# A change to a kernel

A Trainium2 kernel in Tile. Each change is traced through the code before it is run; then its result is given, and at the end why.

## The inputs

From the reference program:

~~~python
D_MODEL = 1024
BATCH = 1
SEQ = 256
DEPTH = 1
D_MIX = D_MODEL
HEAD_DIM = 64
NSA_HEADS = 8
NSA_KV_HEADS = 2
NSA_WIDTH = NSA_HEADS * HEAD_DIM
KV_W = NSA_KV_HEADS * HEAD_DIM
CONV_GROUPS = 8
CONV_WIDTH = D_MIX - NSA_WIDTH
CONV_K = 3
CMP_BLK = 32
CMP_STRIDE = 16
SEL_BLK = 64
SEL_TOPN = 8
WINDOW = 512
Q_BLK = 64
FORCE_SCORE = 1e4
REL_BUCKETS = 32
REL_MAX_DIST = 128
PEER_HEADS = 8
PEER_NKEYS = 128
PEER_EXPERTS = PEER_NKEYS * PEER_NKEYS
PEER_QDIM = 128
PEER_TOPK = 16
PEER_CHUNK = 128
EPS = 1e-6
IN_SIZES = (NSA_WIDTH, KV_W, KV_W, KV_W, KV_W, KV_W, KV_W, NSA_HEADS * 3,
            CONV_WIDTH, CONV_WIDTH, CONV_WIDTH)
IN_COLS = sum(IN_SIZES)
SPLIT_POINTS = tuple(int(v) for v in np.cumsum(IN_SIZES)[:-1])
kernel_name = 'hybrid_nsa_shortconv_peer'
_drawn_inputs = setup_inputs
def setup_inputs(seed: int = 0) -> dict:
    key = jax.random.key(seed)
    ks = jax.random.split(key, 24)
    L, D, dh = DEPTH, D_MODEL, HEAD_DIM
    def nrm(k, shape, s):
        return jax.random.normal(k, shape, jnp.float32) * s
    def gain(k, shape):
        return 1.0 + 0.05 * jax.random.normal(k, shape, jnp.float32)
    return {
        'x': nrm(ks[0], (BATCH, SEQ, D), 1.0),
        'c': nrm(ks[1], (BATCH, D), 1.0),
        'ln_mix_g': gain(ks[2], (L, D)),
        'ln_ffn_g': gain(ks[3], (L, D)),
        'w_mod': nrm(ks[4], (L, D, 6 * D), 0.5 * D ** -0.5),
        'b_mod': nrm(ks[5], (L, 6 * D), 0.02),
        'w_in': nrm(ks[6], (L, D, IN_COLS), D ** -0.5),
        'cmp_pe_k': nrm(ks[7], (L, CMP_BLK, dh), 0.1),
        'cmp_pe_v': nrm(ks[8], (L, CMP_BLK, dh), 0.1),
        'cmp_wk1': nrm(ks[9], (L, CMP_BLK * dh, dh), (CMP_BLK * dh) ** -0.5),
        'cmp_wk2': nrm(ks[10], (L, dh, dh), dh ** -0.5),
        'cmp_wv1': nrm(ks[11], (L, CMP_BLK * dh, dh), (CMP_BLK * dh) ** -0.5),
        'cmp_wv2': nrm(ks[12], (L, dh, dh), dh ** -0.5),
        'conv_w': nrm(ks[13], (L, CONV_K, 1, CONV_WIDTH), CONV_K ** -0.5),
        'norm_attn_g': gain(ks[14], (L, NSA_WIDTH)),
        'norm_conv_g': gain(ks[15], (L, CONV_WIDTH)),
        'w_out': nrm(ks[16], (L, D_MIX, D), D_MIX ** -0.5),
        'peer_wq': nrm(ks[17], (L, D, PEER_HEADS * PEER_QDIM), D ** -0.5),
        'peer_keys': nrm(ks[18], (L, PEER_HEADS, 2, PEER_NKEYS, PEER_QDIM // 2), (PEER_QDIM // 2) ** -0.5),
        'peer_u': nrm(ks[19], (L, PEER_EXPERTS, D), D ** -0.5),
        'peer_v': nrm(ks[20], (L, PEER_EXPERTS, D), PEER_HEADS ** -0.5),
        'rel_table': nrm(ks[21], (REL_BUCKETS, NSA_HEADS), 0.5),
        'ln_final_g': gain(ks[22], (D,)),
    }
def setup_inputs(seed=0):
    import zlib
    import numpy as np
    out = dict(_drawn_inputs(seed))
    spreads = {}
    factors = {'ln_ffn_g': 4.015,
     'cmp_pe_k': 8.0,
     'cmp_pe_v': 3.886,
     'norm_attn_g': 4.927,
     'norm_conv_g': 4.572}
    for name, (base, spread) in spreads.items():
        noise = np.random.default_rng([zlib.crc32(name.encode()), seed]).standard_normal(out[name].shape)
        drawn = base * np.exp(spread * noise) if base else spread * noise
        out[name] = __import__('jax').numpy.asarray(drawn.astype(out[name].dtype))
    for name, factor in factors.items():
        out[name] = (out[name] * factor).astype(out[name].dtype)
    return out
~~~

## The kernel

This version passes the check below. Parts that the changes do not touch are left out, as marked.

~~~python
import math
from contextlib import ExitStack
from itertools import chain, zip_longest
import numpy as np
import concourse.bass as bass
import concourse.tile as tile
from concourse import mybir
from concourse.masks import make_identity
F32 = mybir.dt.float32
F32R = mybir.dt.float32r
F16 = mybir.dt.float16
I32 = mybir.dt.int32
U32 = mybir.dt.uint32
AF = mybir.ActivationFunctionType
OP = mybir.AluOpType
AX = mybir.AxisListType.X
PSUM = bass.MemoryType.PSUM
DRAM = bass.MemoryType.DRAM
T = 256
D = 1024
KT_ = 8
H = 8
NE = 128
XA = 74
EPS = 1e-6
NEG = -1e30
FREE = 1.3
GSC = 2.0 ** 15
(V_C, V_G1, V_G2, V_SH1, V_SC1, V_SH2, V_SC2) = range(0, 56, 8)
V_GA, V_GC, V_CW = 56, 60, 64
NVEC = 76
def layer(nc, tc, d, dbg=None):
    V, S, G, E, Q = nc.vector, nc.scalar, nc.gpsimd, nc.tensor, nc.sync
    es = ExitStack()
    def pool(name, bufs=1, space=None, stack=es, side=None):
        kw = {"space": space} if space is not None else {}
        if side:
            kw["side"] = side
        return stack.enter_context(tc.tile_pool(name=name, bufs=bufs, **kw))
    def show(name, ap):
        if dbg and name in dbg:
            Q.dma_start(dbg[name], ap)
    def mm(out, lhsT, rhs, start, stop):
        E.matmul(out, lhsT, rhs, start=start, stop=stop)
    es.enter_context(tc.manual_schedule())
# ... lines 46 to 48 left out
    def weights(src, n=D):
        raw = wst.tile([128, n], F32, name="wraw", bufs=4)
        Q.dma_start(raw, src)
        return raw
    def split(raw, name="w", p=wst, bufs=3):
        n = raw.shape[1]
        hi = p.tile([128, n], F32R, name=name + "hi", tag=name + "hi", bufs=bufs)
        lo = p.tile([128, n], F32R, name=name + "lo", bufs=bufs)
        if act_busy[0]:
            act_busy[0] -= 1
            V.tensor_copy(hi, raw)
        else:
            S.copy(hi, raw)
        V.tensor_sub(lo, raw, hi.bitcast(F32))
        return hi, lo
# ... lines 64 to 71 left out
    act_busy = [0]
    def ahead(n=3):
        while order and len(ready) < n:
            src, w = order.pop(0)
            ready.append(split(weights(src, w)))
    def next_weights():
        ahead()
        return ready.pop(0)
# ... lines 80 to 83 left out
    aw = pool("awork", stack=fs)
    ps = pool("psf", space=PSUM, stack=fs)
    vec = const.tile([128, NVEC], F32, name="vec")
    S.dma_start(vec, d["vec"])
    xn = f.tile([128, 2, D], F32, name="x")
    for a in range(2):
        Q.dma_start(xn[:, a], d["x"][a * 128:(a + 1) * 128])
    rel = f.tile([33, H], F32, name="rel")
    V.memset(rel, NEG)
    S.dma_start(rel[:32], d["rel"])
    oneh = f.tile([33, 384], F32, name="oneh")
    S.dma_start(oneh, d["oneh"])
    S.preload_act_table_set("natural_log_exp_and_others")
    ones = const.tile([128, 128], F32, name="ones")
    V.memset(ones, 1.0)
    ident = const.tile([128, 128], F32, name="ident")
    make_identity(nc, ident)
    def rstd_steps(out, sums, n, name, rest=None, p=None):
        w = sums.shape[1]
        t = (p or aw).tile([128, 4, w], F32, name=name, bufs=1)
# ... lines 104 to 116 left out
        yield
    def rstd(*args):
        for _ in rstd_steps(*args):
            pass
    cact = const.tile([128, KT_], F32, name="cact")
    ct = f.tile([128, KT_], F32, name="ct")
    S.activation(ct, vec[:, V_C:V_C + 8], AF.Exp, scale=-1.0)
    V.tensor_scalar(ct, ct, 1.0, None, op0=OP.add)
    V.reciprocal(ct, ct)
    V.tensor_mul(cact, vec[:, V_C:V_C + 8], ct)
    def mod_tile(j, k):
        return d["w_mod"][k * 128:(k + 1) * 128, j * D:(j + 1) * D]
    def gather_mod(acc, w, k):
        if k == 0:
            V.tensor_scalar(acc, w, cact[:, 0:1], None, op0=OP.mult)
        else:
            V.scalar_tensor_tensor(acc, w, cact[:, k:k + 1], acc, op0=OP.mult, op1=OP.add)
    def mod_cols(acc, k0, k1):
        p = ps.tile([128, k1 - k0], F32, name="pj", bufs=2)
        for k in range(k0, k1):
            E.matmul(p[:, k - k0:k - k0 + 1], acc[:, k * 128:(k + 1) * 128], ones[:, 0:1], start=k == k0,
                     stop=k == k1 - 1, skip_group_check=True)
        return p
    def mod_vec(j, acc, vb):
        o = const.tile([128, KT_], F32, name="mod%d" % j)
        V.tensor_add(o, mod_cols(acc, 0, KT_), vec[:, vb:vb + KT_])
        return o
    def row_bias(row, out, queue=Q):
        queue.dma_start(out, bass.AP(tensor=d["rows"].tensor, offset=d["rows"].offset + row * D, ap=[[0, 128], [1, D]]))
    def mod_rows(acc, out, bias, psp, tag):
        for n in range(2):
            p = psp.tile([128, 512], F32, name=tag, bufs=2)
            mm(p, ones, acc[:, n * 512:(n + 1) * 512], True, True)
            V.tensor_add(out[:, n * 512:(n + 1) * 512], p, bias[:, n * 512:(n + 1) * 512])
    def macc():
        return f.tile([128, D], F32, name="macc", bufs=4)
    ms1 = f.tile([128, 2], F32, name="ms1")
    r1 = f.tile([128, 2], F32, name="r1")
    xs = [macc() for a in range(2)]
    for a in range(2):
        S.activation(xs[a], xn[:, a], AF.Square, accum_out=ms1[:, a:a + 1])
    rstd(r1, ms1, D, "rs1")
    xT = f.tile([128, KT_, T], F32, name="xT", tag="xT")
    for a in range(2):
        S.activation(xs[a], xn[:, a], AF.Copy, scale=r1[:, a:a + 1])
    for k in range(0, KT_, 2):
        pt = ps.tile([128, 2, T], F32, name="sc", bufs=2)
        for kk in range(2):
            for a in range(2):
                E.transpose(pt[:, kk, a * 128:(a + 1) * 128], xs[a][:, (k + kk) * 128:(k + kk + 1) * 128], ident)
        S.copy(xT[:, k:k + 2], pt)
    skew = dram.tile([128, 384], F32, name="skew")
    rels = f.tile([33, 16, H], F32, name="rels")
    V.tensor_scalar(rels, rel.unsqueeze(1).to_broadcast([33, 16, H]), -1.0, None, op0=OP.mult)
    p = ps.tile([128, 384], F32, name="sc", bufs=2)
    mm(p, rels.rearrange("p r h -> p (r h)"), oneh, True, True)
    sk = f.tile([128, 384], F32, name="sk")
    S.copy(sk, p)
    S.dma_start(skew, sk)
    Wb = f.tile([128, H, T], F32, name="Wb")
    acc = macc()
    for k in range(KT_):
        gather_mod(acc, weights(mod_tile(1, k)), k)
    A1 = const.tile([128, KT_], F32, name="A1")
    sh1 = const.tile([128, KT_], F32, name="sh1")
    pA = mod_cols(acc, 0, KT_)
    acc = macc()
    for k in range(KT_ - 1):
        gather_mod(acc, weights(mod_tile(0, k)), k)
        if k == 4:
            V.tensor_add(A1, pA, vec[:, V_SC1:V_SC1 + KT_])
            V.scalar_tensor_tensor(A1, A1, 1.0, vec[:, V_G1:V_G1 + 8], op0=OP.add, op1=OP.mult)
    w = weights(mod_tile(0, KT_ - 1))
    for k0, k1 in ((0, 2), (2, KT_)):
        cs = slice(k0 * 128, k1 * 128)
        V.scalar_tensor_tensor(acc[:, cs], w[:, cs], cact[:, KT_ - 1:KT_], acc[:, cs], op0=OP.mult, op1=OP.add)
    ahead(1)
    hT = [hp_.tile([128, KT_, T], F32R, name=n) for n in ("hhi", "hlo")]
    for k0, k1 in ((0, 2), (2, KT_)):
        V.tensor_add(sh1[:, k0:k1], mod_cols(acc, k0, k1), vec[:, V_SH1 + k0:V_SH1 + k1])
        for k in range(k0, k1, 2):
            t = aw.tile([128, 2, T], F32, name="ht", tag="pts", bufs=2)
            for i in range(2):
                S.activation(hT[0][:, k + i], xT[:, k + i], AF.Identity, scale=A1[:, k + i:k + i + 1],
                             bias=sh1[:, k + i:k + i + 1])
            V.tensor_scalar(t[:, 0], xT[:, k], A1[:, k:k + 1], sh1[:, k:k + 1], op0=OP.mult, op1=OP.add)
            S.activation(t[:, 1], xT[:, k + 1], AF.Identity, scale=A1[:, k + 1:k + 2], bias=sh1[:, k + 1:k + 2])
            for i in range(2):
                V.tensor_sub(hT[1][:, k + i], t[:, i], hT[0][:, k + i].bitcast(F32))
    def prod3(out, whi, wlo, k_w, k_h, first, last, n=T, off=0):
        hh, hl = hT[0][:, k_h, off:off + n], hT[1][:, k_h, off:off + n]
        mm(out, whi[:, k_w * 128:(k_w + 1) * 128], hh, first, False)
        mm(out, whi[:, k_w * 128:(k_w + 1) * 128], hl, False, False)
        mm(out, wlo[:, k_w * 128:(k_w + 1) * 128], hh, False, last)
    accs = {j: macc() for j in (2, 3, 4)}
    def side_mods():
        tiles = [(j, k) for j in (2, 3, 4) for k in range(KT_)]
        def load(n):
            if n < len(tiles):
                w = f.tile([128, D], F32, name="mraw", bufs=2)
                (Q if n < 2 else G).dma_start(w, mod_tile(*tiles[n]))
                loaded.append(w)
        loaded = []
        load(0)
        load(1)
        yield
        for n, (j, k) in enumerate(tiles):
            gather_mod(accs[j], loaded.pop(0), k)
            load(n + 2)
            yield
    side = side_mods()
    nside = [-1]
    def more_side(n):
        while nside[0] < n:
            next(side, None)
            nside[0] += 1
    def project():
        whi, wlo = next_weights()
        p = ps.tile([128, T], F32, name="pj", bufs=2)
        for k in range(KT_):
            prod3(p, whi, wlo, k, k, k == 0, k == KT_ - 1)
        return p
    KT = f.tile([128, 528], F32, name="KT")
    vc = f.tile([64, 64], F32, name="vc")
    cw1 = [f.tile([128, 16, 64], F32, name="cw1%d" % s, tag="wohi", bufs=4) for s in range(2)]
    cw2 = f.tile([64, 2, 64], F32, name="cw2")
    Ys = []
    for s in range(2):
        Y = f.tile([128, 4, 144], F32, name="Y%d" % s)
# ... lines 246 to 249 left out
        for g in range(2):
            for a in range(2):
                S.copy(Y[a * 64:(a + 1) * 64, g, 0:128], pv[g * 64:(g + 1) * 64, a])
        Ys.append(Y)
        if s == 0:
            for i in range(2):
                Q.dma_start(cw1[i], d["cw1"][:, i])
            Q.dma_start(cw2, d["cw2"])
    def compress(s):
        hp = ps.tile([64, 4, 2, 16], F32, name="pt", bufs=1)
        for j in range(16):
            ya = Ys[s][:, :, j:j + 128].rearrange("p g (n e) -> p g n e", e=8)[:, :, :, 0]
            mm(hp, cw1[s][:, j, :], ya.unsqueeze(2).to_broadcast([128, 4, 2, 16]), j == 0, j == 15)
        yield
        z = aw.tile([64, 4, 2, 16], F32, name="cz", bufs=2)
        S.copy(z[:, 0:3], hp[:, 0:3])
        t = aw.tile([64, 5, 2, 16], F32, name="cg", bufs=2)
        V.tensor_scalar(t[:, 0], z[:, 0:2, 0], z[:, 2, 0, 0:1], None, op0=OP.add)
        V.tensor_mul(t[:, 1], t[:, 0], t[:, 0])
        V.tensor_scalar(t[:, 1], t[:, 1], 0.044715, 1.0, op0=OP.mult, op1=OP.add)
        V.tensor_mul(t[:, 1], t[:, 1], t[:, 0])
        yield
        S.activation(t[:, 2], t[:, 1], AF.Exp, scale=-2.0 * math.sqrt(2.0 / math.pi))
        V.tensor_scalar(t[:, 2], t[:, 2], 1.0, None, op0=OP.add)
        V.reciprocal(t[:, 3], t[:, 2])
        hid = f.tile([64, 2, 32], F32, name="hid%d" % s)
        G.memset(hid, 0.0)
        V.tensor_mul(hid[:, :, 0:15], t[:, 0, :, 0:15], t[:, 3, :, 0:15])
        yield
        p = ps.tile([128, 128], F32, name="pt", bufs=1)
        if s == 0:
            for g in range(2):
                mm(p[g * 64:(g + 1) * 64, 0:16], cw2[:, 0], hid[:, g, 0:16], True, True)
            S.copy(KT[:, 0:16], p[:, 0:16])
        else:
            mm(p[0:64, 0:64], hid, cw2[:, 1], True, True)
            S.copy(vc, p[0:64, 0:64])
        yield
    qT = f.tile([128, 4, T], F32, name="qT")
    def query(c):
        p = project()
        yield
        S.activation(qT[:, c], p, AF.Copy, scale=-0.125)
        yield
    def keys(i):
        p = project()
        yield
        S.copy(KT[:, i:i + T], p)
        yield
    def run(*gens):
        for _ in zip_longest(*gens):
            pass
    com = [compress(s) for s in range(2)]
    more_side(0)
    for i, steps in enumerate((query(0), query(1), query(2), query(3), keys(16), keys(272))):
        next(steps)
        if i < 4:
            next(com[0])
        if i == 1:
            for j in range(0, 128, 16):
                Q.dma_start(Wb[j:j + 16], bass.AP(tensor=skew.tensor, offset=skew.offset + 127 - j,
                                                  ap=[[384 * H - 1, 16], [384, H], [1, T]]))
        next(steps)
        if i >= 3:
            next(com[1])
        more_side(i + 1)
    Pc = [f.tile([128, 2, 32], F32, name="Pc%d" % i) for i in range(2)]
    for t in Pc:
        G.memset(t, 0.0)
    gate = f.tile([128, 2, 24], F32, name="gate")
    vg = f.tile([128, 2, 256], F32, name="vg")
    class Unit:
        def __init__(self, c, qt):
            self.c, self.qt = c, qt
            self.nk, self.ncm = 128 * (qt + 1), 15 if qt else 7
            self.heads, self.PT = [], []
        def scores(self, g):
            c, nk = self.c, self.nk
            gs = slice(g * 64, (g + 1) * 64)
            sc = ps.tile([128, 2, 512], F32, name="sc", bufs=2)
            qa = qT[gs, c, self.qt * 128:(self.qt + 1) * 128]
            mm(sc[:, 0, 0:16 + nk], qa, KT[gs, 0:16 + nk], True, True)
            mm(sc[:, 1, 16:16 + nk], qa, KT[gs, 272:272 + nk], True, True)
            Sb = aw.tile([128, 2, T], F32, name="Sb", bufs=3)
            Sc = aw.tile([128, 16], F32, name="Sc", bufs=4)
            m = aw.tile([128, 3, 3], F32, name="sm", bufs=4)
            self.heads.append((sc, Sb, Sc, m))
        def exps(self, g):
            nk, ncm, h = self.nk, self.ncm, g * 4 + self.c
            sc, Sb, Sc, m = self.heads[g]
            k0 = 31 if self.qt else 159
            for b in range(2):
                V.tensor_tensor_reduce(Sb[:, b, :nk], sc[:, b, 16:16 + nk], Wb[:, h, T - nk:], 1.0, -NEG,
                                       OP.add, OP.min, m[:, 0, b + 1:b + 2])
            V.tensor_tensor_reduce(Sc[:, :ncm], sc[:, 0, :ncm], Wb[:, h, k0:k0 + 16 * (ncm - 1) + 1:16], 1.0, -NEG,
                                   OP.add, OP.min, m[:, 0, 0:1])
            for b in range(2):
                S.activation(Sb[:, b, :nk], Sb[:, b, :nk], AF.Exp, scale=-1.0, bias=m[:, 0, b + 1:b + 2],
                             accum_out=m[:, 1, b + 1:b + 2])
            S.activation(Sc[:, :ncm], Sc[:, :ncm], AF.Exp, scale=-1.0, bias=m[:, 0, 0:1], accum_out=m[:, 1, 0:1])
        def weigh(self):
            nk, ncm = self.nk, self.ncm
            for g in range(2):
                h = g * 4 + self.c
                sc, Sb, Sc, m = self.heads[g]
                V.reciprocal(m[:, 2], m[:, 1])
                V.tensor_mul(m[:, 2], m[:, 2], gate[:, self.qt, h * 3:h * 3 + 3])
                V.tensor_scalar(Pc[self.qt][:, g, :ncm], Sc[:, :ncm], m[:, 2, 0:1], None, op0=OP.mult)
                for b in range(2):
                    V.tensor_scalar(Sb[:, b, :nk], Sb[:, b, :nk], m[:, 2, b + 1:b + 2], None, op0=OP.mult)
        def turn(self, g):
            qt, Sb = self.qt, self.heads[g][1]
            pt = ps.tile([128, 2, qt + 1, 128], F32, name="pt", bufs=1)
            for b in range(2):
                for kt in range(qt + 1):
                    E.transpose(pt[:, b, kt], Sb[:, b, kt * 128:(kt + 1) * 128], ident)
            pts = aw.tile([128, 2, qt + 1, 128], F32, name="pts", bufs=2)
            S.copy(pts, pt)
            self.PT.append(pts)
        def turn_compressed(self):
            pct = ps.tile([64, 128], F32, name="pt", bufs=1)
            E.transpose(pct, Pc[self.qt].rearrange("p g n -> p (g n)"), ident)
            self.pcs = aw.tile([64, 128], F32, name="pcs", bufs=2)
            S.copy(self.pcs, pct)
        def values(self, oT):
            qt, ncm = self.qt, self.ncm
            for g in range(2):
                o = oT[g * 64:(g + 1) * 64, qt * 128:(qt + 1) * 128]
                mm(o, vc[g * 32:g * 32 + ncm], self.pcs[g * 32:g * 32 + ncm], True, False)
                for b in range(2):
                    for kt in range(qt + 1):
                        mm(o, vg[:, kt, b * 128 + g * 64:b * 128 + (g + 1) * 64], self.PT[g][:, b, kt], False,
                           b == 1 and kt == qt)
    units = [Unit(c, qt) for c in range(4) for qt in range(2)]
    for g in range(2):
        units[0].scores(g)
    pv = [ps.tile([128, 280], F32, name="pj", bufs=2) for a in range(2)]
    for k in range(0, KT_, 2):
        whi, wlo = next_weights()
        if k == 2:
            for g in range(2):
                units[0].exps(g)
        if k == 4:
            next(com[1])
        if k in (0, 4):
            more_side(nside[0] + 1)
        for kk in range(2):
            for a in range(2):
                hh, hl = (hT[i][:, k + kk, a * 128:(a + 1) * 128] for i in range(2))
                wh, wl = (w[:, kk * 280:(kk + 1) * 280] for w in (whi, wlo))
                mm(pv[a], hh, wh, k + kk == 0, False)
                mm(pv[a], hh, wl, False, False)
                mm(pv[a], hl, wh, False, k + kk == KT_ - 1)
    for a in range(2):
        S.activation(gate[:, a], pv[a][:, 256:280], AF.Exp, scale=-1.0)
        S.copy(vg[:, a], pv[a][:, :256])
    V.tensor_scalar(gate, gate, 1.0, None, op0=OP.add)
    V.reciprocal(gate, gate)
    rowi = f.tile([128, 1], F32, name="rowi")
    G.iota(rowi, pattern=[[0, 1]], base=0, channel_multiplier=1, allow_small_or_imprecise_dtypes=True)
    V.tensor_scalar(rowi, rowi, 31.0, None, op0=OP.is_ge)
    V.tensor_scalar(gate[:, 0, 0:24:3], gate[:, 0, 0:24:3], rowi, None, op0=OP.mult)
    mc = [f.tile([128, 4, T], F32R, name="mchi"), f.tile([128, 4, T], F32R, name="mclo")]
    sums = [f.tile([128, T], F32, name="sumc"), f.tile([128, T], F32, name="suma")]
    def square(i, c, src):
        if c == 0:
            S.activation(sums[i], src, AF.Square)
        else:
            t = aw.tile([128, T], F32, name="sq", bufs=2)
            S.activation(t, src, AF.Square)
            V.tensor_add(sums[i], sums[i], t)
    def group_rstd(i, name):
        p = ps.tile([128, 2], F32, name="pj", bufs=2)
        for a in range(2):
            mm(p[:, a:a + 1], sums[i][:, a * 128:(a + 1) * 128], ones[:, 0:1], True, True)
        r = f.tile([128, 2], F32, name=name)
        rstd(r, p, 512, name + "t")
        return r
    def out_weights(k):
        return split(weights(d["w_out"][k]), "wo", f, 4)
    def out_products(m, w, a, c0, c1):
        p = ps.tile([128, c1 - c0], F32, name="pj", bufs=2)
        ts = slice(a * 128, (a + 1) * 128)
        for k in range(4):
            mm(p, m[0][:, k, ts], w[k][0][:, c0:c1], k == 0, False)
            mm(p, m[0][:, k, ts], w[k][1][:, c0:c1], False, False)
            mm(p, m[1][:, k, ts], w[k][0][:, c0:c1], False, k == 3)
        return p
    gt1 = f.tile([128, D], F32, name="gt1")
    def add_out(p, r, a, c0, c1):
        t = aw.tile([128, c1 - c0], F32, name="cot", bufs=2)
        V.scalar_tensor_tensor(t, p, r[:, a:a + 1], gt1[:, c0:c1], op0=OP.mult, op1=OP.mult)
        V.tensor_add(xn[:, a, c0:c1], xn[:, a, c0:c1], t)
    def conv():
        bias = aw.tile([128, D], F32, name="mbias", tag="junk", bufs=1)
        row_bias(0, bias)
        w = []
        zs = [aw.tile([128, 2 + T], F32, name="cvz%d" % i) for i in range(2)]
        for z in zs:
            V.memset(z[:, 0:2], 0.0)
        for c in range(4):
            p = project()
            yield
            chs = aw.tile([128, T], F32, name="chs", bufs=2)
            S.copy(chs, p)
            if c > 1:
                w.append(out_weights(2 + 2 * (c - 2) + 2))
            yield
            p = project()
            yield
            z = zs[c % 2]
            V.tensor_mul(z[:, 2:], p, chs)
            y = aw.tile([128, T], F32, name="cvy", bufs=2)
            cw = lambda i: vec[:, V_CW + i * 4 + c:V_CW + i * 4 + c + 1]
            V.tensor_scalar(y, z[:, 2:], cw(2), None, op0=OP.mult)
            V.scalar_tensor_tensor(y, z[:, 1:1 + T], cw(1), y, op0=OP.mult, op1=OP.add)
            V.scalar_tensor_tensor(y, z[:, 0:T], cw(0), y, op0=OP.mult, op1=OP.add)
            if c > 1:
                w.append(out_weights(2 + 2 * (c - 2) + 3))
            yield
            p = project()
            yield
            oc = aw.tile([128, T], F32, name="oc", bufs=1)
            V.tensor_mul(oc, p, y)
            square(0, c, oc)
            gc = vec[:, V_GC + c:V_GC + c + 1]
            S.activation(mc[0][:, c], oc, AF.Copy, scale=gc)
            V.scalar_tensor_tensor(mc[1][:, c], oc, gc, mc[0][:, c].bitcast(F32), op0=OP.mult, op1=OP.subtract)
            if c == 3:
                more_side(8)
                mod_rows(accs[2], gt1, bias, ps, "pj")
                rc = group_rstd(0, "rc")
            yield
        for a in range(2):
            for n in range(2):
                p = out_products(mc, w, a, n * 512, n * 512 + 512)
                yield
                add_out(p, rc, a, n * 512, n * 512 + 512)
                yield
    mah = f.tile([128, 2, 4, T], F32R, name="mah", tag="xT")
    ma = [mah[:, 0], mah[:, 1]]
    fill = conv()
    for u, unit in enumerate(units):
        c, qt = unit.c, unit.qt
        if qt == 0:
            oT = ps.tile([128, T], F32, name="oT", bufs=1)
        if u == 0:
            unit.weigh()
            next(fill)
        after = units[u + 1] if u + 1 < len(units) else None
        for g in range(2):
            unit.turn(g)
            if after:
                after.scores(g)
        unit.turn_compressed()
        if after:
            for g in range(2):
                after.exps(g)
        next(fill, None)
        if after:
            after.weigh()
        next(fill, None)
        more_side(nside[0] + 1)
        unit.values(oT)
        next(fill, None)
        if qt:
            square(1, c, oT)
            ga = vec[:, V_GA + c:V_GA + c + 1]
            S.activation(ma[0][:, c], oT, AF.Copy, scale=ga)
            V.scalar_tensor_tensor(ma[1][:, c], oT, ga, ma[0][:, c].bitcast(F32), op0=OP.mult, op1=OP.subtract)
        next(fill, None)
        more_side(nside[0] + 1)
    for _ in fill:
        pass
    more_side(24)
    ahead()
    w = [ready.pop(0) for _ in range(3)] + [out_weights(3)]
    sh2 = mod_vec(3, accs[3], V_SH2)
    A2 = mod_vec(4, accs[4], V_SC2)
    V.scalar_tensor_tensor(A2, A2, 1.0, vec[:, V_G2:V_G2 + 8], op0=OP.add, op1=OP.mult)
    ra = group_rstd(1, "ra")
    ms2 = f.tile([128, 2, 8], F32, name="ms2")
    def attn_out(p, a, i, c0, c1):
        add_out(p, ra, a, c0, c1)
        j = aw.tile([128, 512], F32, name="j2", tag="junk", bufs=1)
        S.activation(j[:, :c1 - c0], xn[:, a, c0:c1], AF.Square, accum_out=ms2[:, a, i:i + 1])
    def gather_squares(a, i):
        V.tensor_scalar(ms2[:, a, 4 + i:5 + i], ms2[:, a, i:i + 1], 1.0 / D, ms2[:, a, 3 + i:4 + i] if i else EPS,
                        op0=OP.mult, op1=OP.add)
    def diagonal(a, i):
        rstd(ms2[:, a, 7:8], ms2[:, a, i:i + 1], D, "rs2%d" % a, ms2[:, a, 3 + i:4 + i])
        dg = aw.tile([128, 128], F32, name="dg", bufs=2)
        V.tensor_scalar(dg, ident, ms2[:, a, 7:8], None, op0=OP.mult)
        return dg
    def norm_turned(a, dg):
        out = []
        for k in range(0, KT_, 4):
            p = ps.tile([128, 4, 128], F32, name="sc", bufs=2)
            for kk in range(4):
                mm(p[:, kk], xn[:, a, (k + kk) * 128:(k + kk + 1) * 128], dg, True, True)
            out.append(p)
        return out
    def modulate2(a, pts):
        ts = slice(a * 128, (a + 1) * 128)
        t = aw.tile([128, KT_, 128], F32, name="ht2", bufs=1)
        for k in range(4):
            V.tensor_scalar(t[:, k], pts[0][:, k], A2[:, k:k + 1], sh2[:, k:k + 1], op0=OP.mult, op1=OP.add)
            S.copy(hT[0][:, k, ts], t[:, k])
            V.tensor_sub(hT[1][:, k, ts], t[:, k], hT[0][:, k, ts].bitcast(F32))
            yield
        for k in range(4, 8):
            S.activation(t[:, k], pts[1][:, k - 4], AF.Identity, scale=A2[:, k:k + 1], bias=sh2[:, k:k + 1])
            S.copy(hT[0][:, k, ts], t[:, k])
            V.tensor_sub(hT[1][:, k, ts], t[:, k], hT[0][:, k, ts].bitcast(F32))
            yield
    p0 = out_products(ma, w, 0, 0, 512)
    p1 = out_products(ma, w, 0, 512, 1024)
    attn_out(p0, 0, 0, 0, 512)
    gather_squares(0, 0)
    p2 = out_products(ma, w, 1, 0, 512)
    attn_out(p1, 0, 1, 512, 1024)
    dg = diagonal(0, 1)
    p3 = out_products(ma, w, 1, 512, 768)
    attn_out(p2, 1, 0, 0, 512)
    gather_squares(1, 0)
    pts = norm_turned(0, dg)
    p4 = out_products(ma, w, 1, 768, 1024)
    attn_out(p3, 1, 1, 512, 768)
    gather_squares(1, 1)
    mod = modulate2(0, pts)
    for _ in range(4):
        next(mod)
    attn_out(p4, 1, 2, 768, 1024)
    dg = diagonal(1, 2)
    run(mod)
    run(modulate2(1, norm_turned(1, dg)))
    x1d = dram.tile([128, 2, D], F32, name="x1d")
    G.dma_start(x1d, xn)
# ... lines 588 to 591 left out
    i1T = gp.tile([128, T], F16, name="i1T")
    i2T = gp.tile([128, T], F16, name="i2T")
    gT = [gp.tile([128, T], F16, name="gThi"), gp.tile([128, T], F16, name="gTlo")]
    iot = gp.tile([128, 128, 4], F16, name="iot")
    Ba = pool("Ba").tile([128, T // 4, XA, 4], F32, name="Ba")
    ps = pool("psg", space=PSUM)
    tk = ExitStack()
    k = pool("topk", stack=tk)
    kps = pool("pstk", space=PSUM, stack=tk)
    iof = k.tile([128, 128, 4], F32, name="iof")
    G.iota(iof, pattern=[[1, 128], [0, 4]], base=0, channel_multiplier=0, allow_small_or_imprecise_dtypes=True)
    V.tensor_copy(iot, iof)
    io50 = k.tile([128, 50], F32, name="io50")
    G.iota(io50, pattern=[[1, 50]], base=0, channel_multiplier=0, allow_small_or_imprecise_dtypes=True)
    pk = k.tile([128, H, 128], F32, name="pk")
    G.dma_start(pk, d["pk"])
    sco = k.tile([128, 2, H, 2, 128], F32, name="sco")
    def queries():
        def score(q, h):
            p = [kps.tile([128, 2, 128], F32, name="pk", bufs=2) for s in range(2)]
            for a in range(2):
                for s in range(2):
                    half = slice(s * 64, (s + 1) * 64)
                    mm(p[s][:, a], q[half, a * 128:(a + 1) * 128], pk[half, h], True, True)
            for s in range(2):
                S.copy(sco[:, :, h, s], p[s])
        q = None
        for h in range(H):
            whi, wlo = next_weights()
            p = kps.tile([128, T], F32, name="pq", bufs=2)
# ... lines 622 to 625 left out
            q = k.tile([128, T], F32, name="pqs", bufs=2)
            S.copy(q, p)
            yield
        yield
        score(q, H - 1)
    def topk():
        v = k.tile([128, 16, 2, 16], F32, name="tv")
        ix = k.tile([128, 16, 2, 16], U32, name="tix")
        lo8, hi8 = slice(0, 8), slice(8, 16)
        def top16(v, ix, srcs, n):
            ms = [k.tile([128, n], F32, name="tm%d_%d" % (n, i), bufs=2) for i in range(len(srcs))]
# ... lines 637 to 654 left out
        ixf = k.tile([128, 16, 2, 16], F32, name="ixf")
# ... lines 656 to 658 left out
        cand = k.tile([128, 16, 50], F32, name="cand")
        cid = k.tile([128, 16, 50], F32, name="cid")
        for t, o in ((v, cand), (ixf, cid)):
            at = 0
            for a in range(5):
                n = 16 // (a + 1)
                V.tensor_tensor(o[:, :, at:at + n], t[:, :, 0, a:a + 1].to_broadcast([128, 16, n]),
                                t[:, :, 1, 0:n], op=OP.add)
                at += n
            V.tensor_tensor(o[:, :, at:at + 6].rearrange("p t (a b) -> p t a b", b=2),
                            t[:, :, 0, 5:8].unsqueeze(3).to_broadcast([128, 16, 3, 2]),
                            t[:, :, 1, 0:2].unsqueeze(2).to_broadcast([128, 16, 3, 2]), op=OP.add)
            at += 6
            V.tensor_tensor(o[:, :, at:at + 8], t[:, :, 0, 8:16], t[:, :, 1, 0:1].to_broadcast([128, 16, 8]),
                            op=OP.add)
            yield 1.10
        tv = k.tile([128, 16, 16], F32, name="t16")
        tp = k.tile([128, 16, 16], U32, name="tp")
# ... lines 677 to 680 left out
        w = k.tile([128, 16, 16], F32, name="w16")
        V.tensor_tensor(w, tv, tv[:, :, 0:1].to_broadcast([128, 16, 16]), op=OP.subtract)
        yield 0.35
        S.activation(w, w, AF.Exp)
        act_busy[0] = 1
        yield 1.20
        den = k.tile([128, 2, 16], F32, name="den")
# ... lines 688 to 690 left out
        tpf = k.tile([128, 16, 16], F32, name="tpf")
        V.tensor_copy(tpf, tp)
        yield 0.00
        eid = k.tile([128, 16, 16], F32, name="eid")
        for th in range(16):
            e = k.tile([128, 16, 50], F32, name="eq", bufs=2)
# ... lines 697 to 704 left out
        ei = k.tile([128, 3, T], I32, name="ei")
        for a in range(2):
            ts = slice(a * 128, (a + 1) * 128)
            p = kps.tile([128, 2, 128], F32, name="pk", bufs=2)
# ... lines 709 to 711 left out
            ws = k.tile([128, 128], F32, name="ws", bufs=2)
# ... lines 713 to 720 left out
    def gelu_tile(B, j):
        whi, wlo = next_weights()
        p = ps.tile([128, T], F32, name="ps", bufs=2)
        for kk in range(KT_):
            prod3(p, whi, wlo, kk, kk, kk == 0, kk == KT_ - 1)
        S.activation(B[:, :, j, :], p.rearrange("p (b t) -> p b t", t=4), AF.Gelu_apprx_tanh)
    def last_gate():
        acc = k.tile([128, D], F32, name="gacc")
        for j in range(KT_):
            gather_mod(acc, weights(mod_tile(5, j)), j)
            yield 1.2
        bias = k.tile([128, D], F32, name="gbias")
        row_bias(1, bias, G)
        yield 0.0
        mod_rows(acc, bias, bias, kps, "pq")
        V.tensor_scalar(bias, bias, 1.0 / GSC, None, op0=OP.mult)
        G.dma_start(gt2d, bias)
        yield 0.6
    gt2d = dram.tile([128, D], F32, name="gt2d")
# ... lines 740 to 759 left out
    Bb = pool("Bb").tile([128, T // 4, NE - XA, 4], F32, name="Bb")
    ap = pool("apool")
    ops = pool("psout", space=PSUM)
    acc = [[ops.tile([128, 512], F32, name="acc%d%d" % (a, n)) for n in range(2)] for a in range(2)]
# ... lines 764 to 766 left out
    class Gate:
        def __init__(self, B, e0, n):
            self.B, self.e0, self.n = B, e0, n
            self.tb, self.hot, self.sums = 0, None, None
        def onehots(self):
# ... lines 772 to 775 left out
            o2 = oh.tile([128, 2, 128, 4], F16, name="o2", bufs=2)
            V.tensor_tensor(o2, iot.unsqueeze(1).to_broadcast([128, 2, 128, 4]),
                            b4(i2T[:, ts]).to_broadcast([128, 2, 128, 4]), op=OP.is_equal)
            o1 = oh.tile([128, 2, n, 4], F16, name="o1", bufs=1)
# ... lines 780 to 782 left out
            for s in range(2):
                t = oh.tile([128, 2, n, 4], F16, name="gw%d" % s, bufs=2)
# ... lines 785 to 788 left out
        def products(self):
            if self.hot is None:
                return
            tb, o2, gw = self.hot
            ps_ = []
            for a in range(2):
                p = gps.tile([128, 4, 128], F32, name="pg", bufs=2)
                for b in range(4):
                    mm(p[:, b, :self.n], o2[:, a, :, b], gw[0][:, a, :, b], True, False)
                    mm(p[:, b, :self.n], o2[:, a, :, b], gw[1][:, a, :, b], False, True)
                ps_.append(p)
            self.hot, self.sums = None, (tb, ps_)
        def multiply(self):
            if self.sums is None:
                return
            tb, ps_ = self.sums
            for a in range(2):
                Bv = self.B[:, tb * 2 + a].rearrange("p e t -> p t e")
                V.tensor_tensor(Bv, ps_[a][:, :, :self.n], Bv, op=OP.mult)
            self.sums = None
        def finish(self):
            while self.hot or self.sums or self.tb < T // 8:
                self.multiply()
                self.products()
                self.onehots()
    def split_acts(i):
# ... lines 815 to 817 left out
        src = B[:, :, j:j + 2, :].rearrange("p b e t -> p e b t")
        ah = ap.tile([128, 2, T], F32R, name="ah", bufs=2)
        al = ap.tile([128, 2, T], F32R, name="al", bufs=2)
# ... lines 821 to 826 left out
    def out_tile(i, acts, w, a, ns=(0, 1)):
        (ah, al), (vh, vl) = acts, w
        ts = slice(a * 128, (a + 1) * 128)
        for l, r, st, sp in ((ah, vh, True, False), (ah, vl, False, False), (al, vh, False, True)):
            for n in ns:
                mm(acc[a][n], l[:, i % 2, ts], r[:, n * 512:(n + 1) * 512], st and i == 0, sp and i == NE - 1)
    gate = Gate(Ba, 0, XA)
# ... lines 834 to 845 left out
    gate = Gate(Bb, XA, NE - XA)
    gate.onehots()
    for i in range(0, NE - 2, 2):
# ... lines 849 to 862 left out
        if i == XA - 4:
# ... lines 864 to 866 left out
            x1 = fin.tile([128, 2, D], F32, name="x1")
            g2 = fin.tile([128, D], F32, name="g2")
            lnf = fin.tile([128, D], F32, name="lnf")
# ... lines 870 to 875 left out
    for tiles, a, n in ((last[:2], 0, 0), (last[:2], 0, 1), (last[2:], 0, 0), (last[2:], 0, 1), (last, 1, 0), (last, 1, 1)):
        for i, t, wt in tiles:
            out_tile(i, t, wt, a, (n,))
    ms = fin.tile([128, 2, 8], F32, name="ms")
    y = fin.tile([128, 2, D], F32, name="y")
    def residual(a, n, c0=0, c1=512):
        cs = slice(n * 512 + c0, n * 512 + c1)
        t = fin.tile([128, c1 - c0], F32, name="ft%d" % c0)
        V.tensor_mul(t, acc[a][n][:, c0:c1], g2[:, cs])
        yield
        V.tensor_add(x1[:, a, cs], x1[:, a, cs], t)
        yield
    def squares(a, i, c0, c1, out):
        S.activation(out[:, :c1 - c0], x1[:, a, c0:c1], AF.Square, accum_out=ms[:, a, i:i + 1])
    def gather(a, i):
        V.tensor_scalar(ms[:, a, 4 + i:5 + i], ms[:, a, i:i + 1], 1.0 / D, ms[:, a, 3 + i:4 + i] if i else EPS,
                        op0=OP.mult, op1=OP.add)
    def norm(a, i):
        return rstd_steps(ms[:, a, 7:8], ms[:, a, i:i + 1], D, "rs3%d" % a, ms[:, a, 3 + i:4 + i], fin)
    def store(a, eng, c0, c1):
        eng.dma_start(d["out"][a * 128:(a + 1) * 128, c0:c1], y[:, a, c0:c1])
# ... lines 897 to 909 left out
    ra, rb = residual(1, 1, 0, 256), residual(1, 1, 256, 512)
# ... lines 911 to 935 left out
def _onehot():
    dist = 255 - np.arange(384)
    n = np.maximum(dist, 0)
    ratio = np.log(np.maximum(n, 1).astype(np.float32) / np.float32(16)) / np.float32(math.log(128 / 16))
    large = 16 + (ratio.astype(np.float32) * np.float32(16)).astype(np.int32)
    bucket = np.where(n < 16, n, np.minimum(large, 31))
    o = np.zeros((33, 384), np.float32)
    o[np.where(dist >= 0, bucket, 32), np.arange(384)] = 1.0
    return o
def _tiles(w):
    n = w.shape[1] // 128
    return w.reshape(8, 128, n, 128).transpose(2, 1, 0, 3)
# ... lines 948 to 958 left out
    vec = np.concatenate([col(np.asarray(c)[0]), col(ln_mix_g[0]), col(ln_ffn_g[0]), col(bm[0]), col(bm[1]),
                          col(bm[3]), col(bm[4]), col(np.asarray(norm_attn_g)[0][perm]), col(norm_conv_g[0])]
                         + [col(np.asarray(conv_w)[0, i, 0]) for i in range(3)], axis=1)
# ... lines 962 to 976 left out
def kernel(**inputs):
# ... lines 978 to 982 left out
    for name, a in arrays.items():
        d[name] = nc.dram_tensor(name, a.shape, mybir.dt.from_np(a.dtype), kind="ExternalInput").ap()
    d["out"] = nc.dram_tensor("out", (T, D), F32, kind="ExternalOutput").ap()
# ... lines 986 to 990 left out
~~~

## The check

Each version is built for the chip and then run in the instruction-level simulator with its race detector on. The run must end, and the outputs must be finite and agree with the reference within bounds. A version can fail by a data race, a semaphore race, a deadlock, NaN or inf, wrong values, a read of memory that it has not written, or a refusal by the build. The simulator fills memory that was never written with NaN and refuses most reads of bytes that still belong to an earlier tile. Tile gives a tile its slot at its first write; tiles of one tag take their slots in the order in which the code first writes them, while other ready work may be reordered; a deadlock over slots is found when the kernel is built.

## Change 1, to the kernel above

~~~diff
--- before.py
+++ after.py
@@ -221,7 +221,12 @@
         load(1)
         yield
         for n, (j, k) in enumerate(tiles):
-            gather_mod(accs[j], loaded.pop(0), k)
+            w = loaded.pop(0)
+            if n < 8 or k == 0:
+                gather_mod(accs[j], w, k)
+            else:
+                S.activation(w, w, AF.Copy, scale=cact[:, k:k + 1])
+                G.tensor_add(accs[j], accs[j], w)
             load(n + 2)
             yield
     side = side_mods()
@@ -237,7 +242,8 @@
             prod3(p, whi, wlo, k, k, k == 0, k == KT_ - 1)
         return p
     KT = f.tile([128, 528], F32, name="KT")
-    vc = f.tile([64, 64], F32, name="vc")
+    vc = f.tile([64, 2, 64], F32, name="vc")
+    V.memset(vc, 0.0)
     cw1 = [f.tile([128, 16, 64], F32, name="cw1%d" % s, tag="wohi", bufs=4) for s in range(2)]
     cw2 = f.tile([64, 2, 64], F32, name="cw2")
     Ys = []
@@ -283,7 +289,8 @@
             S.copy(KT[:, 0:16], p[:, 0:16])
         else:
             mm(p[0:64, 0:64], hid, cw2[:, 1], True, True)
-            S.copy(vc, p[0:64, 0:64])
+            for g in range(2):
+                S.copy(vc[g * 32:(g + 1) * 32, g], p[g * 32:(g + 1) * 32, 0:64])
         yield
     qT = f.tile([128, 4, T], F32, name="qT")
     def query(c):
@@ -330,33 +337,23 @@
             qa = qT[gs, c, self.qt * 128:(self.qt + 1) * 128]
             mm(sc[:, 0, 0:16 + nk], qa, KT[gs, 0:16 + nk], True, True)
             mm(sc[:, 1, 16:16 + nk], qa, KT[gs, 272:272 + nk], True, True)
-            Sb = aw.tile([128, 2, T], F32, name="Sb", bufs=3)
-            Sc = aw.tile([128, 16], F32, name="Sc", bufs=4)
-            m = aw.tile([128, 3, 3], F32, name="sm", bufs=4)
-            self.heads.append((sc, Sb, Sc, m))
+            if g == 0:
+                self.m = aw.tile([128, 3, 2, 3], F32, name="sm", bufs=3)
+            self.heads.append((sc, aw.tile([128, 2, T], F32, name="Sb", bufs=3)))
         def exps(self, g):
             nk, ncm, h = self.nk, self.ncm, g * 4 + self.c
-            sc, Sb, Sc, m = self.heads[g]
+            (sc, Sb), m, pc = self.heads[g], self.m, Pc[self.qt]
             k0 = 31 if self.qt else 159
             for b in range(2):
                 V.tensor_tensor_reduce(Sb[:, b, :nk], sc[:, b, 16:16 + nk], Wb[:, h, T - nk:], 1.0, -NEG,
-                                       OP.add, OP.min, m[:, 0, b + 1:b + 2])
-            V.tensor_tensor_reduce(Sc[:, :ncm], sc[:, 0, :ncm], Wb[:, h, k0:k0 + 16 * (ncm - 1) + 1:16], 1.0, -NEG,
-                                   OP.add, OP.min, m[:, 0, 0:1])
+                                       OP.add, OP.min, m[:, 0, g, b + 1:b + 2])
+            V.tensor_tensor_reduce(pc[:, g, :ncm], sc[:, 0, :ncm], Wb[:, h, k0:k0 + 16 * (ncm - 1) + 1:16], 1.0, -NEG,
+                                   OP.add, OP.min, m[:, 0, g, 0:1])
             for b in range(2):
-                S.activation(Sb[:, b, :nk], Sb[:, b, :nk], AF.Exp, scale=-1.0, bias=m[:, 0, b + 1:b + 2],
-                             accum_out=m[:, 1, b + 1:b + 2])
-            S.activation(Sc[:, :ncm], Sc[:, :ncm], AF.Exp, scale=-1.0, bias=m[:, 0, 0:1], accum_out=m[:, 1, 0:1])
-        def weigh(self):
-            nk, ncm = self.nk, self.ncm
-            for g in range(2):
-                h = g * 4 + self.c
-                sc, Sb, Sc, m = self.heads[g]
-                V.reciprocal(m[:, 2], m[:, 1])
-                V.tensor_mul(m[:, 2], m[:, 2], gate[:, self.qt, h * 3:h * 3 + 3])
-                V.tensor_scalar(Pc[self.qt][:, g, :ncm], Sc[:, :ncm], m[:, 2, 0:1], None, op0=OP.mult)
-                for b in range(2):
-                    V.tensor_scalar(Sb[:, b, :nk], Sb[:, b, :nk], m[:, 2, b + 1:b + 2], None, op0=OP.mult)
+                S.activation(Sb[:, b, :nk], Sb[:, b, :nk], AF.Exp, scale=-1.0, bias=m[:, 0, g, b + 1:b + 2],
+                             accum_out=m[:, 1, g, b + 1:b + 2])
+            S.activation(pc[:, g, :ncm], pc[:, g, :ncm], AF.Exp, scale=-1.0, bias=m[:, 0, g, 0:1],
+                         accum_out=m[:, 1, g, 0:1])
         def turn(self, g):
             qt, Sb = self.qt, self.heads[g][1]
             pt = ps.tile([128, 2, qt + 1, 128], F32, name="pt", bufs=1)
@@ -371,15 +368,31 @@
             E.transpose(pct, Pc[self.qt].rearrange("p g n -> p (g n)"), ident)
             self.pcs = aw.tile([64, 128], F32, name="pcs", bufs=2)
             S.copy(self.pcs, pct)
-        def values(self, oT):
-            qt, ncm = self.qt, self.ncm
+        def values(self):
+            qt = self.qt
+            self.ob = ps.tile([128, 2, 3, 64], F32, name="pt", bufs=1)
+            mm(self.ob[:, :, 0], self.pcs, vc, True, True)
             for g in range(2):
-                o = oT[g * 64:(g + 1) * 64, qt * 128:(qt + 1) * 128]
-                mm(o, vc[g * 32:g * 32 + ncm], self.pcs[g * 32:g * 32 + ncm], True, False)
                 for b in range(2):
                     for kt in range(qt + 1):
-                        mm(o, vg[:, kt, b * 128 + g * 64:b * 128 + (g + 1) * 64], self.PT[g][:, b, kt], False,
-                           b == 1 and kt == qt)
+                        mm(self.ob[:, g, 1 + b], self.PT[g][:, b, kt], vg[:, kt, b * 128 + g * 64:b * 128 + (g + 1) * 64],
+                           kt == 0, kt == qt)
+        def combine(self):
+            m, qt, c = self.m, self.qt, self.c
+            V.reciprocal(m[:, 2], m[:, 1])
+            gs = gate[:, qt].rearrange("p (g c b) -> p g c b", g=2, c=4)[:, :, c]
+            V.tensor_mul(m[:, 2], m[:, 2], gs)
+            self.o = aw.tile([128, 2, 64], F32, name="oq", bufs=2)
+            for g in range(2):
+                V.tensor_scalar(self.o[:, g], self.ob[:, g, 0], m[:, 2, g, 0:1], None, op0=OP.mult)
+                for b in (1, 2):
+                    V.scalar_tensor_tensor(self.o[:, g], self.ob[:, g, b], m[:, 2, g, b:b + 1], self.o[:, g],
+                                           op0=OP.mult, op1=OP.add)
+            j = aw.tile([128, 128], F32, name="oj", bufs=1)
+            S.activation(j, self.o.rearrange("p g d -> p (g d)"), AF.Square, accum_out=sqa[:, qt, c:c + 1])
+        def turn_out(self, oT):
+            E.transpose(oT[:, self.qt * 128:(self.qt + 1) * 128], self.o.rearrange("p g d -> p (g d)"), ident)
+    sqa = f.tile([128, 2, 4], F32, name="sqa")
     units = [Unit(c, qt) for c in range(4) for qt in range(2)]
     for g in range(2):
         units[0].scores(g)
@@ -410,21 +423,14 @@
     V.tensor_scalar(rowi, rowi, 31.0, None, op0=OP.is_ge)
     V.tensor_scalar(gate[:, 0, 0:24:3], gate[:, 0, 0:24:3], rowi, None, op0=OP.mult)
     mc = [f.tile([128, 4, T], F32R, name="mchi"), f.tile([128, 4, T], F32R, name="mclo")]
-    sums = [f.tile([128, T], F32, name="sumc"), f.tile([128, T], F32, name="suma")]
-    def square(i, c, src):
+    sums = f.tile([128, T], F32, name="sums")
+    def square(c, src):
         if c == 0:
-            S.activation(sums[i], src, AF.Square)
+            S.activation(sums, src, AF.Square)
         else:
             t = aw.tile([128, T], F32, name="sq", bufs=2)
             S.activation(t, src, AF.Square)
-            V.tensor_add(sums[i], sums[i], t)
-    def group_rstd(i, name):
-        p = ps.tile([128, 2], F32, name="pj", bufs=2)
-        for a in range(2):
-            mm(p[:, a:a + 1], sums[i][:, a * 128:(a + 1) * 128], ones[:, 0:1], True, True)
-        r = f.tile([128, 2], F32, name=name)
-        rstd(r, p, 512, name + "t")
-        return r
+            V.tensor_add(sums, sums, t)
     def out_weights(k):
         return split(weights(d["w_out"][k]), "wo", f, 4)
     def out_products(m, w, a, c0, c1):
@@ -471,14 +477,18 @@
             yield
             oc = aw.tile([128, T], F32, name="oc", bufs=1)
             V.tensor_mul(oc, p, y)
-            square(0, c, oc)
+            square(c, oc)
             gc = vec[:, V_GC + c:V_GC + c + 1]
             S.activation(mc[0][:, c], oc, AF.Copy, scale=gc)
             V.scalar_tensor_tensor(mc[1][:, c], oc, gc, mc[0][:, c].bitcast(F32), op0=OP.mult, op1=OP.subtract)
             if c == 3:
                 more_side(8)
                 mod_rows(accs[2], gt1, bias, ps, "pj")
-                rc = group_rstd(0, "rc")
+                p = ps.tile([128, 2], F32, name="pj", bufs=2)
+                for a in range(2):
+                    mm(p[:, a:a + 1], sums[:, a * 128:(a + 1) * 128], ones[:, 0:1], True, True)
+                rc = f.tile([128, 2], F32, name="rc")
+                rstd(rc, p, 512, "rct")
             yield
         for a in range(2):
             for n in range(2):
@@ -489,45 +499,51 @@
     mah = f.tile([128, 2, 4, T], F32R, name="mah", tag="xT")
     ma = [mah[:, 0], mah[:, 1]]
     fill = conv()
+    oT = None
+    def finish(unit):
+        nonlocal oT
+        c = unit.c
+        if unit.qt == 0:
+            oT = ps.tile([128, T], F32, name="oT", bufs=1)
+        unit.turn_out(oT)
+        if unit.qt:
+            ga = vec[:, V_GA + c:V_GA + c + 1]
+            S.activation(ma[0][:, c], oT, AF.Copy, scale=ga)
+            V.scalar_tensor_tensor(ma[1][:, c], oT, ga, ma[0][:, c].bitcast(F32), op0=OP.mult, op1=OP.subtract)
+    next(fill)
     for u, unit in enumerate(units):
-        c, qt = unit.c, unit.qt
-        if qt == 0:
-            oT = ps.tile([128, T], F32, name="oT", bufs=1)
-        if u == 0:
-            unit.weigh()
-            next(fill)
         after = units[u + 1] if u + 1 < len(units) else None
         for g in range(2):
             unit.turn(g)
             if after:
                 after.scores(g)
         unit.turn_compressed()
+        if u:
+            finish(units[u - 1])
         if after:
             for g in range(2):
                 after.exps(g)
         next(fill, None)
-        if after:
-            after.weigh()
         next(fill, None)
         more_side(nside[0] + 1)
-        unit.values(oT)
+        unit.values()
+        unit.combine()
         next(fill, None)
-        if qt:
-            square(1, c, oT)
-            ga = vec[:, V_GA + c:V_GA + c + 1]
-            S.activation(ma[0][:, c], oT, AF.Copy, scale=ga)
-            V.scalar_tensor_tensor(ma[1][:, c], oT, ga, ma[0][:, c].bitcast(F32), op0=OP.mult, op1=OP.subtract)
         next(fill, None)
         more_side(nside[0] + 1)
     for _ in fill:
         pass
+    finish(units[-1])
     more_side(24)
     ahead()
     w = [ready.pop(0) for _ in range(3)] + [out_weights(3)]
     sh2 = mod_vec(3, accs[3], V_SH2)
     A2 = mod_vec(4, accs[4], V_SC2)
     V.scalar_tensor_tensor(A2, A2, 1.0, vec[:, V_G2:V_G2 + 8], op0=OP.add, op1=OP.mult)
-    ra = group_rstd(1, "ra")
+    ra = f.tile([128, 2], F32, name="ra")
+    t = f.tile([128, 2], F32, name="sqt")
+    V.tensor_reduce(t, sqa, axis=AX, op=OP.add)
+    rstd(ra, t, 512, "rat")
     ms2 = f.tile([128, 2, 8], F32, name="ms2")
     def attn_out(p, a, i, c0, c1):
         add_out(p, ra, a, c0, c1)
@@ -581,6 +597,7 @@
         next(mod)
     attn_out(p4, 1, 2, 768, 1024)
     dg = diagonal(1, 2)
+    ahead()
     run(mod)
     run(modulate2(1, norm_turned(1, dg)))
     x1d = dram.tile([128, 2, D], F32, name="x1d")
~~~

### Trace

1. The hunks in order.
 - `side_mods`: for `n >= 8` and `k > 0`, scaling moves to ScalarE in place in `w` (tag `mraw`, 2 slots) and the add moves to GpSimd on `accs[j]`.
 - `vc` becomes [64, 2, 64], zeroed. `compress(1)` fills two diagonal blocks from its `pt` bank.
 - `scores`/`exps`: `Sc` goes. `m` becomes one [128, 3, 2, 3] tile per unit (`sm`, 3 slots). Compressed scores go straight into `Pc[qt]`. `weigh` is gone.
 - `values` writes a token-major `ob` [128, 2, 3, 64] in tag `pt`. `combine` is new (`oq`, `oj`, `sqa`), and so is `turn_out` into `oT`.
 - `sums` becomes one tile, and `group_rstd` is inlined in `conv`.
 - The main loop gains `finish` for the preceding unit. `ra` comes from `sqa`.
 - An extra `ahead()` stands before `run(mod)`.

2. `side_mods`. Does any consumer see an accumulator half done? `tiles` holds j=2 at n=0..7, j=3 at 8..15, j=4 at 16..23. n=8 and n=16 have k=0, so VectorE initialises `accs[3]` and `accs[4]`. n=9 runs `S.activation(w, w, AF.Copy, scale=cact[:, 1:2])`, then `G.tensor_add(accs[3], accs[3], w)`. That equals the old multiply-add apart from rounding. The operands are fp32 in SBUF, so GpSimd may read them. Consecutive adds work on the same partitions, each of which stays with the same Q7 core. The V-to-G and S-to-G dependences are tile accesses, which Tile guards with semaphores.

3. Can the GpSimd queue block itself here? It now carries the add of n and then the DMA `load(n + 2)`, which reuses the slot of n. That DMA waits for the add just ahead of it. The add waits for ScalarE, which waits for load n, issued two trips earlier. Every wait points backwards in program order, so no cycle forms. `more_side(8)` in `conv` still finishes n=7, and `more_side(24)` precedes `mod_vec(3, ...)`.

4. `vc`. Which rows and columns are nonzero? `hid` is [64, 2, 32], so row g*32+n of `p` is block n of group g. `S.copy(vc[g * 32:(g + 1) * 32, g], p[g * 32:(g + 1) * 32, 0:64])` starts at partitions 0 and 32. The off-diagonal halves keep `V.memset(vc, 0.0)`, and `hid` was zeroed, so rows n=15..31 are zero too. `com[1]` advances at i=3, 4, 5 and at k=4. The fourth advance runs these copies, before any `values`.

5. `exps` into `Pc`. Could another unit overwrite live data? Units alternate qt 0, 1, 0, and so on. Unit 0 writes `Pc[0]` at k=2 of the value loop, after `G.memset(t, 0.0)`. In trip u=0, `turn_compressed` reads `Pc[0]`, then unit 1 writes `Pc[1]`. In trip u=1, `Pc[1]` is read, then unit 2 writes `Pc[0]`, whose reader was in trip 0. Each qt always writes the same ncm columns (7 or 15), so the padding stays zero.

6. Slots of `m` and `Sb`. Unit u's `m` is first written in trip u-1 and last used by `combine` in trip u, when unit u+1's is also live: two of three slots. All six entries of `m[:, 1]` (g 0..1, b 0..2) are written by `accum_out` before `V.reciprocal(m[:, 2], m[:, 1])`. `Sb` needs four tiles across two units on three slots. The fourth is written in `exps(1)`, after `turn(0)` has read the first. The removed `weigh` was also a user of `Sb`, `m` and `Pc`; nothing else depended on its writes, as the weights now apply after the product.

7. Fully masked rows. For qt=0, rows 0..30, every compressed score is about 1e30, the minimum is the same, and the exponential is 1, so the sum is 7. These ones now go through the matmul unweighted. The gate was multiplied by `rowi` before the main loop, so `m[:, 2, g, 0]` is 0 there and the finite product vanishes. No infinity is made.

8. `values`. `ob` is 2·3·64·4 = 1536 bytes, one bank. `mm(self.ob[:, :, 0], self.pcs, vc, True, True)` has K=64, M=128, N=128, written as two runs of 64 with step 192. Group g receives only rows g*32.., thanks to the zero blocks. Then each (g, b) group runs kt=0..qt with `start` at kt=0 and closes before the next starts. Each `start` clears the bank's written bits, but the Trainium skill's PSUM page states that only bits are cleared, not data, and no earlier group accumulates again. For qt=1 the kt=1 product comes directly after kt=0, so it adds.

9. Tag `pt` has one slot. Its order in a trip is turn(0), turn(1), `pct`, `ob`, and every earlier tile is read out by an `S.copy` already issued. `ob` is last read by `combine`, immediately after `values`, and the next trip's turn(0) waits for it. `combine` waits on `ob`, `gate` and `m` only, all earlier. No slot cycle arises. Each VectorE instruction there has just one PSUM tensor input (`ob`), with `self.o` in SBUF.

10. Gate indexing: `gate[:, qt]` is 24 = (g c b), and column g*12+c*3+b equals h*3+b with h=g*4+c. The product shape is [128, 2, 3] on both sides.

11. `finish`. `self.o` is [tokens, g*64+d], so its transpose puts g*64+d on partitions and tokens on columns, the old `oT` layout. Unit 0 is turned at u=1 (new `oT`), unit 1 at u=2 with the two `ma` reads, unit 2 at u=3, and unit 7 after the loop. `oT` keeps its one slot, since its readers stand before the next allocation. `oq` has two slots and needs at most one pending. `ma` is complete before `out_products(ma, ...)`. The `nonlocal oT` is bound by `oT = None`.

12. `ra`. Every `sqa[:, qt, c]` is written once by `accum_out`, as the sum over 128 columns of o². Reducing over c gives the 512-wide sum per token, before the `V_GA` gain, as the old `square(1, c, oT)` did. `rstd` taking an SBUF sum matches the `ms1` call; the body of `rstd_steps` is partly left out. In `conv` the inlined `rc` keeps the same `pj` order and the name `rct`.

13. `ahead()` before `run(mod)`. Could it need slots of weights still in use? Three `whi`/`wlo` pairs were popped into `w`. Their last readers are the products of `p4`, issued earlier. The `order` list is left out; if empty, the call does nothing. `wst` is used by the later stage as well, so it outlives `f`.

14. Space. PSUM: sc 4 banks, pt 1, pj 2, oT 1, eight as before. SBUF before the change, from printed tiles padded to 32 bytes: f 114976, aw 36832, const 1504, hT 16384, wst 40960, together 210656. Change: vc +256, sums −1024, sqa and sqt +64, Sc −256, sm +32, oq +1024, oj +512, net +608, giving 211264 against about 212,800. The left-out lines would need about 1,550 to 2,150 bytes of further tiles to break it, and nothing printed suggests that.

15. Weighing. No place gives a certain fault. The riskiest new access is the reuse of `Pc[qt]` as live exponential storage across units, closed by `unit.turn_compressed()` standing before `after.exps(g)` with alternating qt. Next comes the SBUF margin of about 1,550 bytes. The forecast is that this version passes.

Verdict before the run: it passes the check (chance of passing: 87 in 100).

### Result

The version passed the check.

## Why change 1 passed

A near version failed with a data race:

~~~text
PsumBankConflict: PSUM bank conflict (core 0): PE WRITE(pt_877) and the earlier PE WRITE(pt_877) both use PSUM bank 6, partitions 0-31, and nothing orders them: the earlier instruction is PE instruction #370 and engine PE is only synchronized with PE instructions through #345. PSUM collision: two Tensor Engine matmuls from different row tiles (stationary operands at SBUF partitions 0 and 32, tiling mode 32x128) write the same PSUM bank quadrant (partitions 0-127 and 0-127) without ordering. The PE array runs different row tiles of one tiling mode concurrently; on trn2 this is NRT error 1004 (PSUM_COLLISION) at 4 or more fp32 columns per matmul and silently wrong sums at 1-2 columns.
[cut]
~~~

From that version to this one:

~~~diff
--- before.py
+++ after.py
@@ -243,5 +243,6 @@
         return p
     KT = f.tile([128, 528], F32, name="KT")
-    vc = f.tile([64, 64], F32, name="vc")
+    vc = f.tile([64, 2, 64], F32, name="vc")
+    V.memset(vc, 0.0)
     cw1 = [f.tile([128, 16, 64], F32, name="cw1%d" % s, tag="wohi", bufs=4) for s in range(2)]
     cw2 = f.tile([64, 2, 64], F32, name="cw2")
@@ -289,5 +290,6 @@
         else:
             mm(p[0:64, 0:64], hid, cw2[:, 1], True, True)
-            S.copy(vc, p[0:64, 0:64])
+            for g in range(2):
+                S.copy(vc[g * 32:(g + 1) * 32, g], p[g * 32:(g + 1) * 32, 0:64])
         yield
     qT = f.tile([128, 4, T], F32, name="qT")
@@ -368,8 +370,8 @@
             S.copy(self.pcs, pct)
         def values(self):
-            qt, ncm = self.qt, self.ncm
+            qt = self.qt
             self.ob = ps.tile([128, 2, 3, 64], F32, name="pt", bufs=1)
+            mm(self.ob[:, :, 0], self.pcs, vc, True, True)
             for g in range(2):
-                mm(self.ob[:, g, 0], self.pcs[g * 32:g * 32 + ncm], vc[g * 32:g * 32 + ncm], True, True)
                 for b in range(2):
                     for kt in range(qt + 1):
~~~

The place most likely to break was the compressed-value product in `values`. In the near version it ran once per group: `self.pcs[g * 32:g * 32 + ncm]` against `vc[g * 32:g * 32 + ncm]`, with 7 or 15 rows starting at SBUF partitions 0 and 32. The output `self.ob[:, g, 0]` covers all 128 partitions of one `pt` bank. The message reports two matmuls from row tiles 0 and 32, tiling mode 32x128, in bank 6. The pair is the g=0 and g=1 products: no other printed matmul into a `pt` tile has a stationary operand that starts at partition 32.

The rule comes from the message and from the Trainium skill's PSUM page: two row tiles of one tiling mode must not write one bank quadrant unordered.

Here one matmul does both groups: `mm(self.ob[:, :, 0], self.pcs, vc, True, True)`, 64 rows from partition 0. The zeroed `vc` with two filled diagonal blocks keeps the groups apart. The remaining products into `ob` contract all 128 rows, so no second row tile writes that bank.

The kernel before the change also split rows at 0 and 32, but its outputs `oT[g * 64:(g + 1) * 64, ...]` lay in different quadrants. The simulator pass leaves the chip unproved.

The trace in hindsight. Step 8 decided the numerics: one K=64 product, zero blocks, closed accumulation groups. It never asked about row tiles, the risk the near run shows, so the forecast was reached without the main reason.

Step 9 is false in "`combine` waits on `ob`, `gate` and `m` only": it also takes an `oq` slot, freed by `turn_out` two units back, and its activation reuses the single `oj` slot. These waits also point to earlier work. Step 9 also says each VectorE instruction "has just one PSUM tensor input"; the reciprocal and the gate multiply have none. Step 6's "nothing else depended on its writes" is too wide: the old `turn` and `turn_compressed` read the `Sb` and `Pc` that `weigh` had scaled, and `combine` now applies those weights.

Recounted, step 14's 210656, 608 and 211264 hold. The pass settles its doubt about unseen tiles. Step 12 left part of `rstd_steps` unseen, and step 13 left `order` unseen.

To carry over. When a matmul's output moves from per-group partitions to all token partitions of one PSUM bank, check the start partitions of the contraction operands: products from different row tiles of one tiling mode must not share a bank quadrant unordered.
